# A change to a kernel

A Trainium2 kernel in Tile. Each change is traced through the code before it is run; then its result is given, and at the end why.

## The inputs

From the reference program:

~~~python
D_MODEL = 1024
BATCH = 1
SEQ = 1024
DEPTH = 1
CHUNK = 64
D_PLE = 256
N_MIXERS = 4
D_GROUP = D_MODEL // N_MIXERS
D_MIX = N_MIXERS * D_GROUP
HEAD_DIM = 64
N_GROUP_HEADS = D_GROUP // HEAD_DIM
GMLP_BLOCK = 128
DN_CONV = 4
RW_DECAY_LORA = 64
RW_AAA_LORA = 64
RW_GATE_LORA = 128
RW_LNX_EPS = 64e-5
CONF_CONV = 31
D_FF = 256 * round(8 * D_MODEL / (3 * 256))
FFN_CONV = 3
NORM_EPS = 1e-6
LN_EPS = 1e-5
A_COLS = 2 * D_GROUP
B_COLS = 4 * D_GROUP + 2 * N_GROUP_HEADS
C_COLS = 3 * D_GROUP + RW_DECAY_LORA + RW_AAA_LORA + RW_GATE_LORA
D_COLS = 2 * D_GROUP
D_IN = A_COLS + B_COLS + C_COLS + D_COLS
_first_inputs = first_inputs
_narrow_inputs = first_inputs
MEM_LEN = 256
D_MIX_2 = D_MODEL
SSD_WIDTH = D_MIX_2 // 2
SSD_HEAD_DIM = 64
SSD_HEADS = SSD_WIDTH // SSD_HEAD_DIM
SSD_GROUPS = 2
SSD_HEADS_PER_GROUP = SSD_HEADS // SSD_GROUPS
SSD_STATE = 128
SSD_CONV = 4
SSD_CHUNK = 128
SSD_XBC = SSD_WIDTH + 2 * SSD_GROUPS * SSD_STATE
S5_WIDTH = D_MIX_2 // 4
def setup_inputs(seed=0):
    out = dict(first_inputs(seed))
    for name, value in second_inputs(seed + 1).items():
        if name != "x":
            out[name + "_2"] = value
    return out
def setup_inputs(seed=0):
    import zlib
    import numpy as np
    out = dict(_drawn_inputs(seed))
    spreads = {}
    factors = {}
    for name, (base, spread) in spreads.items():
        noise = np.random.default_rng([zlib.crc32(name.encode()), seed]).standard_normal(out[name].shape)
        drawn = base * np.exp(spread * noise) if base else spread * noise
        out[name] = jnp.asarray(drawn.astype(out[name].dtype))
    for name, factor in factors.items():
        out[name] = (out[name] * factor).astype(out[name].dtype)
    return out
~~~

## The kernel

This version passes the check below. Parts that the changes do not touch are left out, as marked.

~~~python
import math
from contextlib import ExitStack
import numpy as np
import concourse.bass as bass
import concourse.tile as tile
from concourse import mybir
from concourse._compat import with_exitstack
DT = mybir.dt
F32 = DT.float32
F32R = DT.float32r
I32 = DT.int32
AF = mybir.ActivationFunctionType
ALU = mybir.AluOpType
AX = mybir.AxisListType
PSUM = bass.MemoryType.PSUM
DRAM = bass.MemoryType.DRAM
P = 128
T = 1024
D = 1024
KD = D // P
HALF = 512
Q = 256
NQ = T // Q
DFF = 2816
NF = DFF // P
ALPHA = 2.0 ** 0.25
# ... lines 27 to 34 stand in the diff
    ("lnx_g", 2), ("lnx_b", 2), ("dn_cw", 24), ("dn_o_g", 1), ("cf_cw", 62),
    ("cf_b", 2), ("cf_g", 2), ("cf_lb", 2), ("ffn_cw", 66), ("bs", 4),
    ("sd_cw", 32), ("sd_cb", 8), ("sd_nw", 4), ("s5_gb", 2), ("rg_cw", 8), ("rg_cb", 2), ("rg_ba", 2),
    ("rg_bx", 2), ("rg_lam", 2), ("ln1_g", 8), ("ln1_b", 8), ("ln2_g", 8), ("ln2_b", 8),
# ... lines 39 to 67 left out
class Emit:
    def __init__(self, ctx, tc, a, out, dbg=None):
        self.ctx, self.tc, self.nc = ctx, tc, tc.nc
        self.a, self.out = a, out
        self.dbg = dbg or {}
        self.n = 0
        self.turn = {}
# ... lines 75 to 82 stand in the diff
        return self.t(self.psp, [P, HALF], f"bank{banks[n % len(banks)]}")
    def early(self, off=200000):
        return self.tc.high_priority(off)
    def setup(self):
        nc, tc, ctx = self.nc, self.tc, self.ctx
        cp = self.cp = ctx.enter_context(tc.tile_pool(name="const", bufs=1))
        self.psp = ctx.enter_context(tc.tile_pool(name="psum", bufs=1, space=PSUM))
        self.dram = ctx.enter_context(tc.tile_pool(name="scratch", bufs=1, space=DRAM))
        self.col_t = self.t(cp, [P, NCOL], "cols")
        with self.early(300000):
# ... lines 93 to 96 left out
        self.sp = ctx.enter_context(tc.tile_pool(name="small", bufs=2))
    def k(self, name, n=None):
        if name == "ident":
            name, n = "ident4", P
        o = KOFF[name]
        return self.cst[:, o:o + (n or dict(CST)[name])]
    def col(self, name, i):
        o = COFF[name] + i
        return self.col_t[:, o:o + 1]
    def colr(self, name):
        o = COFF[name]
        return self.col_t[:, o:o + dict(COLS)[name]]
# ... lines 109 to 121 stand in the diff
            nc.vector.tensor_sub(lo[:, :n], raw[:, :n], hi[:, :n].bitcast(F32))
        return hi[:, :n], lo[:, :n]
    def mm3(self, ps, wh, wl, xh, xl, first, last, swap=False):
        mm = self.nc.tensor.matmul
        if not swap:
            mm(ps, lhsT=wh, rhs=xh, start=first, stop=False)
            mm(ps, lhsT=wh, rhs=xl, start=False, stop=False)
            mm(ps, lhsT=wl, rhs=xh, start=False, stop=last)
        else:
            mm(ps, lhsT=xh, rhs=wh, start=first, stop=False)
            mm(ps, lhsT=xh, rhs=wl, start=False, stop=False)
            mm(ps, lhsT=xl, rhs=wh, start=False, stop=last)
    def split(self, hi, lo, x):
        self.nc.scalar.copy(hi, x)
        self.nc.vector.tensor_sub(lo, x, hi.bitcast(F32))
    def rsqrt(self, v, n, pool=None, tag="rs"):
        nc = self.nc
        sp = pool or self.sp
# ... lines 140 to 144 left out
        for _ in range(3):
# ... lines 146 to 150 left out
        ps = self.psum(kind)
# ... lines 152 to 156 left out
        ps = self.psum(kind)
# ... lines 158 to 162 left out
    def expneg(self, x, n, sp, tag, pw=3, th=None, e=None):
# ... lines 164 to 166 left out
        nc.scalar.activation(th, x, AF.Tanh, scale=0.5 / 2 ** pw)
# ... lines 168 to 172 left out
        for _ in range(pw):
# ... lines 174 to 213 left out
        ps = self.bcast_tok(r, 4)
# ... lines 215 to 222 left out
    def rms_next(self, hf, acc, g, ks=range(KD)):
# ... lines 224 to 227 left out
    def gemm(self, unit, act, sink, kd=KD):
        wh, wl = unit
        wh = wh.rearrange("p (k n) -> p k n", k=kd)
        wl = wl.rearrange("p (k n) -> p k n", k=kd)
        for hf in range(2):
# ... lines 233 to 237 left out
    def phase1(self, mc):
        nc, tc = self.nc, self.tc
        with ExitStack() as st:
            hp = st.enter_context(tc.tile_pool(name="hn", bufs=1, reuse_waits="tile"))
            self.open_rstd(hp)
            act = [(self.t(hp, [P, KD, HALF], f"hi{h}", F32R), self.t(hp, [P, KD, HALF], f"lo{h}", F32R)) for h in range(2)]
            with tc.tile_pool(name="xin", bufs=1) as xp, tc.tile_pool(name="xt", bufs=2) as xt:
                one = self.t(xp, [P, 1], "one")
                nc.vector.memset(one, 1.0)
                un, xs = [], []
# ... lines 248 to 269 left out
            zp = st.enter_context(tc.tile_pool(name="zp", bufs=2, reuse_waits="tile"))
            cfp = st.enter_context(tc.tile_pool(name="cfp", bufs=1, reuse_waits="tile"))
            self.rwkv_setup(mc)
            h2 = self.proj_d(un, act, cfp, zp)
            with tc.tile_pool(name="gm", bufs=1, reuse_waits="tile") as gm:
# ... lines 275 to 299 left out
    def proj_a(self, act, cfp, zp):
# ... lines 301 to 304 left out
        for m, (dst, nw) in enumerate(((u2, 264), (v2, 256))):
            un = [self.wload(self.a["w_u" if m == 0 else "w_v"][kk], 4 * nw) for kk in range(2)]
            un = [(h.rearrange("p (k n) -> p k n", k=4), l.rearrange("p (k n) -> p k n", k=4)) for h, l in un]
            for tt in range(8):
                hf, o = tt // 4, (tt % 4) * P
                ps = self.psum("mm")
                for k in range(KD):
                    wh, wl = un[k // 4]
# ... lines 313 to 327 left out
        nc.scalar.activation(s, s, AF.Tanh, scale=math.sqrt(2.0 / math.pi))
        nc.vector.scalar_tensor_tensor(out, s, 1.0, x, op0=ALU.add, op1=ALU.mult)
    def gmlp(self, u2, v2, cfp, zp):
# ... lines 331 to 346 left out
        for q in range(4):
            sl = v2[:, 2 * q:2 * q + 2]
            nc.vector.tensor_mul(sl, sl, vgb[:, 0].unsqueeze(1).to_broadcast([P, 2, Q]))
            nc.vector.tensor_add(sl, sl, vgb[:, 1].unsqueeze(1).to_broadcast([P, 2, Q]))
        for h in range(4):
            ps = self.psum("s")
            pv = ps.rearrange("p (n d) -> p n d", n=8)
# ... lines 354 to 360 left out
                    nc.tensor.transpose(ps[:, i * P:(i + 1) * P], u2[:, hf * 4 + i, j * P:(j + 1) * P], self.k("ident"))
# ... lines 362 to 407 left out
    def conformer(self, h2, cfp, zp):
# ... lines 409 to 415 left out
        for hf in range(2):
            sl = slice(hf * HALF, (hf + 1) * HALF)
# ... lines 418 to 439 left out
    def derive(self):
        nc, cp = self.nc, self.cp
        def aff(name, mul, add):
            src = self.colr(name)
# ... lines 444 to 470 left out
    def inverse(self, nts, ip, n):
# ... lines 472 to 493 left out
        for dst, src, sc in ((x, xl, scr[0]), (xt, xlt, scr[1])):
# ... lines 495 to 517 left out
        ps = self.psum("inv")[:, :Q].rearrange("p (h n) -> p h n", h=8)
# ... lines 519 to 523 left out
        ps = self.psum("inv")[:, :Q].rearrange("p (h n) -> p h n", h=8)
# ... lines 525 to 531 left out
        for c in range(2):
# ... lines 533 to 537 left out
            nc.scalar.copy(y[64:128], ps[64:128, :Q].rearrange("p (h n) -> p h n", h=4))
            ps = self.psum("inv")
# ... lines 540 to 557 left out
    def rwkv_a(self, c, rp, lp):
        nc = self.nc
        V, A, G, PE = nc.vector, nc.scalar, nc.gpsimd, nc.tensor
        ident = self.k("ident")
        pm = self.t(rp, [P, 8, P], "rwpm", bufs=2)
        nc.sync.dma_start(pm, self.zc[:, :, c * P:(c + 1) * P].rearrange("k p t -> p k t"))
        r, k, v = pm[:, 0:2], pm[:, 2:4], pm[:, 4:6]
# ... lines 565 to 571 stand in the diff
        thw = tmp()
        for j in range(2):
            A.activation(thw[:, j], ps[:, 0, j], AF.Tanh, scale=0.5, bias=self.hw0[:, j:j + 1])
        ps = bank()
# ... lines 576 to 580 left out
        for j in range(2):
            A.activation(tha[:, j], ps[:, 0, j], AF.Tanh, scale=0.5, bias=self.ha0[:, j:j + 1])
        gate = self.t(lp, [P, 2, P], "rwgate")
        A.copy(gate, ps[:, 1])
# ... lines 585 to 587 left out
        A.activation(q, u, AF.Copy, scale=_cosh[3], bias=_cosh[2])
        V.tensor_mul(q, q, u)
        V.scalar_tensor_tensor(q, q, _cosh[1], u, op0=ALU.add, op1=ALU.mult)
        s = tmp()
        A.activation(s, u, AF.Copy, scale=_sinh[2], bias=_sinh[1])
        V.tensor_mul(s, s, u)
        V.scalar_tensor_tensor(s, s, _sinh[0], thw, op0=ALU.add, op1=ALU.mult)
        w = tmp()
        V.scalar_tensor_tensor(w, q, _cosh[0], s, op0=ALU.add, op1=ALU.subtract)
        wi = tmp()
        V.scalar_tensor_tensor(wi, q, _cosh[0], s, op0=ALU.add, op1=ALU.add)
# ... lines 599 to 609 left out
        kp = tmp()
# ... lines 611 to 615 left out
        ar = self.t(lp, [P, 2, 2, P], "rwar")
        V.tensor_mul(ar[:, :, 0], kkr, E[:, :, 0:P])
        V.tensor_mul(ar[:, :, 1], r, E[:, :, 1:P + 1])
        kh = self.t(rp, [P, 2, P], "rwkh")
        V.tensor_mul(kh, kp, Ei)
        bh = self.t(rp, [P, 2, P], "rwbh")
        V.scalar_tensor_tensor(bh, tha, 1.0, kkr, op0=ALU.add, op1=ALU.mult)
# ... lines 623 to 626 left out
        V.tensor_mul(rk, r, kp)
        ps = bank()
# ... lines 629 to 634 left out
        V.reciprocal(d2, d2)
        V.tensor_mul(bh, bh, d2)
        bv = self.t(lp, [P, 2, P], "rwbv")
        V.tensor_mul(bv, ps[:, 0], v)
        ps = bank()
        for j in range(2):
            PE.transpose(ps[:, 0, j], v[:, j], ident)
        for j in range(2):
            PE.matmul(ps[:, 1, j], lhsT=kh[:, j], rhs=dg[:, j], start=True, stop=True)
        vk = self.t(lp, [P, 2, 2, P], "rwvk")
        A.copy(vk, ps)
        bhT = self.t(lp, [P, 2, P], "rwbhT")
        ps = bank()
        for j in range(2):
            PE.matmul(ps[:, 0, j], lhsT=bh[:, j], rhs=dg[:, j], start=True, stop=True)
        A.copy(bhT, ps[:, 0])
        mp = self.cst[:, KOFF["strT"]:KOFF["strT"] + 2 * P].rearrange("p (a n) -> p a n", a=2)
        m4 = self.t(lp, [P, 4, 2, 2, P], "rwm4")
# ... lines 653 to 659 stand in the diff
            for n, cs in ((P, slice(64, P)), (64, slice(0, 64))):
                V.tensor_mul(m4[0:n, h, :, :, cs], ps[0:n, :, :, cs], mp[0:n, :, cs].unsqueeze(1).to_broadcast([n, 2, 2, 64]))
        return gate, ec, ar, bv, bhT, vk, m4
    def rwkv_c(self, parts, xt, yp, yy):
        nc = self.nc
        V, A, PE = nc.vector, nc.scalar, nc.tensor
        gate, ec, ar, bv, bhT, vk, m4 = parts
# ... lines 667 to 670 left out
        def read(a, w, x):
            ps = self.psum("cr")
            for j in range(2):
                PE.matmul(ps[:, j * P:(j + 1) * P], lhsT=ar[:, j, a], rhs=self.S[:, j], start=True, stop=False)
                for h in (2 * j, 2 * j + 1):
                    hs = slice(h * 64, (h + 1) * 64)
# ... lines 677 to 680 left out
        A.copy(r0, read(0, [m4[:, :, 0, 0]], [vT]))
        ps = self.psum("cr")
# ... lines 683 to 694 left out
    def dn_setup(self, keep, pool):
        nc = self.nc
        V, A = nc.vector, nc.scalar
        def sc(tag, n=32):
            return self.t(pool, [P, n], tag)
        def kp(tag, n=32):
            return self.t(keep, [P, n], tag)
        al = sc("dnal")
# ... lines 703 to 712 left out
        V.tensor_scalar(be, be, 0.5, 0.5, op0=ALU.mult, op1=ALU.add)
        ps = self.psum("ad")
# ... lines 715 to 736 left out
    def deltanet_a(self, c, rp, lp):
        nc = self.nc
        V, A, PE = nc.vector, nc.scalar, nc.tensor
        ident = self.k("ident")
# ... lines 741 to 750 left out
        ps = self.psum("ad")
# ... lines 752 to 768 left out
        ps = self.psum("ad")
# ... lines 770 to 777 left out
        at, nt = (self.t(lp, [P, 4, P], z) for z in ("dnat", "dnnt"))
        ps = self.psum("ad")
# ... lines 780 to 795 left out
    def deltanet_c(self, c, parts, xt, yp, ot):
        nc = self.nc
        V, A, PE = nc.vector, nc.scalar, nc.tensor
        kq, gt, d2b, oq, khT, vb, at, _ = parts
# ... lines 800 to 803 left out
        ps = self.psum("cd")
# ... lines 805 to 810 left out
        ps = self.psum("cd")
# ... lines 812 to 814 left out
        vh = self.t(yp, [P, Q], "dnvh")
        V.tensor_mul(h4(vh), h4(ps[:, :Q]), bc(d2b))
        ps = self.psum("cd")
# ... lines 818 to 833 left out
    def heads_out(self, c, ra, da, y8, yp):
        nc = self.nc
        V, A, PE = nc.vector, nc.scalar, nc.tensor
# ... lines 837 to 845 left out
        V.tensor_reduce(va, sq, axis=AX.X, op=ALU.add)
# ... lines 847 to 852 left out
        V.tensor_tensor(y8, y8, rs.unsqueeze(2).to_broadcast([P, 8, 64]), op=ALU.mult)
        ps = self.psum("ho").rearrange("p (j t) -> p j t", j=4)
        yf = y8.rearrange("p (j e) d -> p j (e d)", e=2)
        for j in range(4):
            PE.transpose(ps[:, j], yf[:, j], self.k("ident"))
        yo = self.t(yp, [P, 4, P], "yo")
        for j in range(2):
            A.activation(yo[:, 2 + j], ps[:, j], AF.Identity, scale=self.col("lnx_g", j), bias=self.col("lnx_b", j))
# ... lines 861 to 863 left out
        nc.sync.dma_start(self.od[2:6, :, c * P:(c + 1) * P].rearrange("k p t -> p k t"), yo)
    def mixers1(self):
        tc = self.tc
        with ExitStack() as st:
# ... lines 868 to 877 stand in the diff
                y8 = self.t(yp, [P, 8, 64], "y8", bufs=2)
                self.rwkv_c(ra, xt, yp, y8[:, 0:4])
                self.deltanet_c(c, da, xt, yp, y8[:, 4:8])
                with self.early(500):
                    self.heads_out(c, ra, da, y8, yp)
            for c in range(T // P):
                lp = lps[c % len(lps)]
                ra = self.rwkv_a(c, rp, lp)
                with self.early(2000):
                    da = self.deltanet_a(c, rp, lp)
                with self.early(200):
                    xt = self.inverse((ra[6][:, :, 1, 0], da[7]), ip, c)
# ... lines 890 to 900 stand in the diff
        if not isinstance(srcs, list):
            srcs = [srcs[i] for i in range(srcs.shape[0])]
        if not isinstance(group, tuple):
            group = (group,) * -(-len(srcs) // group)
        ends = np.cumsum(group)
        for g, e in zip(ends - group, ends):
            un = [(n, srcs[n] if isinstance(srcs[n], tuple) else self.wload(srcs[n], kd * P)) for n in range(g, min(e, len(srcs)))]
            un = [(n, h.rearrange("p (k n) -> p k n", k=kd), l.rearrange("p (k n) -> p k n", k=kd)) for n, (h, l) in un]
            for hf in range(2):
                for n, wh, wl in un:
                    ps = self.psum(kind)
                    for k in range(kd):
                        self.mm3(ps, wh[:, k], wl[:, k], act[hf][0][:, k], act[hf][1][:, k], k == 0, k == kd - 1)
                    with self.early(100000):
                        sink(n, hf, ps)
    def gemm_lag(self, srcs, act, sink, lag, extra):
        un = {}
        N = srcs.shape[0]
        for i in range(N + lag):
            for n, hf in ((i, 0), (i - lag, 1)):
                if not 0 <= n < N:
                    continue
                if hf == 0:
                    o = n % (3 + extra) < 3
                    un[n] = [v.rearrange("p (k n) -> p k n", k=KD) for v in self.wload(srcs[n], KD * P, None if o else self.x4)]
                wh, wl = un[n]
                ps = self.psum("l1" if hf else "mm")
                for k in range(KD):
                    self.mm3(ps, wh[:, k], wl[:, k], act[hf][0][:, k], act[hf][1][:, k], k == 0, k == KD - 1)
                with self.early(100000):
                    sink(n, hf, ps)
    def open_mid(self):
        self.wp = self.ctx.enter_context(self.tc.tile_pool(name="wts", bufs=3, reuse_waits="tile"))
        hp = self.ctx.enter_context(self.tc.tile_pool(name="mid", bufs=1, reuse_waits="tile"))
# ... lines 935 to 939 left out
    def wout1(self):
        nc, tc = self.nc, self.tc
        with tc.tile_pool(name="wo", bufs=4, side="right", reuse_waits="tile") as wp:
# ... lines 943 to 956 left out
    def ffn(self, fp):
        nc = self.nc
        V, A = nc.vector, nc.scalar
        blocks = [(0, 2)] + [(f, 4) for f in range(2, NF, 4)]
        sx = ExitStack()
        sp = sx.enter_context(self.tc.tile_pool(name="s5m", bufs=1, side="right", reuse_waits="tile"))
        for fi, (ft, nf) in enumerate(blocks):
# ... lines 964 to 969 left out
            if last:
                sx.close()
                np_ = sx.enter_context(self.tc.tile_pool(name="nacc", bufs=1, side="right", reuse_waits="tile"))
# ... lines 973 to 1028 left out
    def ple(self, fp):
        nc = self.nc
        V, A = nc.vector, nc.scalar
        ph = self.t(fp, [P, 2, T], "phi", F32R, bufs=1)
        pl = self.t(fp, [P, 2, T], "plo", F32R, bufs=1)
        for k in range(2):
            for hf in range(2):
                sl = slice(hf * HALF, (hf + 1) * HALF)
                x = self.t(fp, [P, HALF], "t2k", bufs=4)
                nc.sync.dma_start(x, self.a["pT"][k, :, sl])
                self.split(ph[:, k, sl], pl[:, k, sl], x)
        acc = self.accs(fp)
        wp = [None, None]
        def sink(n, hf, ps):
            if n % 4 == 0 and hf == 0:
                w = self.wload(self.a["w_pp"][n // 4], 1024)
                wp[n // 4] = [v.rearrange("p (k n) -> p k n", k=2) for v in w]
            wh, wl = wp[n // 4]
# ... lines 1047 to 1049 left out
            sl = slice(hf * HALF, (hf + 1) * HALF)
            ns = slice(n % 4 * P, (n % 4 + 1) * P)
            ps2 = self.psum("s")
            for k in range(2):
                self.mm3(ps2, wh[:, k, ns], wl[:, k, ns], ph[:, k, sl], pl[:, k, sl], k == 0, k == 1)
# ... lines 1055 to 1058 left out
                self.rms_next(hf, acc[hf], "fin_g")
                for k in range(KD):
                    x = self.h[hf][:, k]
                    V.scalar_tensor_tensor(x, x, self.col("fin_g", k), self.rb[hf], op0=ALU.mult, op1=ALU.mult)
# ... lines 1063 to 1095 stand in the diff
        act = self.act
        for hf in range(2):
            nc.sync.dma_start(self.hd[hf], self.h[hf])
# ... lines 1099 to 1105 left out
        def pool(st, name, bufs):
            return st.enter_context(tc.tile_pool(name=name, bufs=bufs, side="right", reuse_waits="tile"))
        zs = ExitStack()
        zp = pool(zs, "z2", 2)
        with ExitStack() as st:
            s5 = pool(st, "s5", 1)
            rg = pool(st, "rg", 1)
# ... lines 1113 to 1118 left out
            self.s5(s5)
# ... lines 1120 to 1132 left out
            def zgemm(m, nw):
                un = [self.wload(self.a["w_z0" if m == 0 else "w_z1"][kk], 4 * nw) for kk in range(2)]
                un = [(h.rearrange("p (k n) -> p k n", k=4), l.rearrange("p (k n) -> p k n", k=4)) for h, l in un]
                for tt in range(8):
                    hf, o = tt // 4, (tt % 4) * P
                    ps = self.psum("mm")
                    for k in range(KD):
                        wh, wl = un[k // 4]
# ... lines 1141 to 1153 left out
            with tc.tile_pool(name="sdt", bufs=1, side="right", reuse_waits="tile") as tp:
# ... lines 1155 to 1175 left out
        with ExitStack() as st:
            sd = pool(st, "sd", 2)
            zgemm(1, 256)
            for j in range(2):
                for hf in range(2):
                    y = self.t(sd, [P, HALF], "sdxe")
                    nc.sync.dma_start(y.rearrange("p (s k) -> p s k", s=8), self.y5[j, :, :, hf * 64:(hf + 1) * 64])
                    hi, lo = (v[:, 4 + j].rearrange("p (k s) -> p s k", s=8) for v in act[hf])
# ... lines 1184 to 1189 left out
        hf = sl.start // HALF
        s = slice(sl.start - hf * HALF, sl.stop - hf * HALF)
        self.split(self.act[hf][0][:, k, s], self.act[hf][1][:, k, s], x)
    def rglru(self, xr, gr, big, rg):
        nc = self.nc
        V, A, PE, G = nc.vector, nc.scalar, nc.tensor, nc.gpsimd
# ... lines 1196 to 1202 left out
        sp = self.softplus(self.nlam, 2, self.sp, "rgsp")
# ... lines 1204 to 1208 left out
        for j in range(2):
# ... lines 1210 to 1213 left out
            for hf in range(2):
                sl = slice(hf * HALF, (hf + 1) * HALF)
# ... lines 1216 to 1238 left out
            for hf in range(2):
                sl = slice(hf * HALF, (hf + 1) * HALF)
# ... lines 1241 to 1243 left out
    def s5_setup(self, sp):
        nc = self.nc
        V, A, PE, G = nc.vector, nc.scalar, nc.tensor, nc.gpsimd
        NG = 16
# ... lines 1248 to 1251 left out
        def sm(tag):
# ... lines 1253 to 1302 left out
        A.activation(t, t, AF.Tanh, scale=0.5)
# ... lines 1304 to 1309 left out
        V.tensor_scalar(big, big, 0.25, None, op0=ALU.is_gt)
# ... lines 1311 to 1343 left out
        un = self.t(sp, [P, 2, NG], "s5un")
        b8 = sm("s5b8")
        V.tensor_scalar(b8, b, 8.0, None, op0=ALU.mult)
        sn, cs, _ = sincos(b8)
# ... lines 1348 to 1350 left out
        V.tensor_scalar(a8, a, 8.0, None, op0=ALU.mult)
# ... lines 1352 to 1371 left out
        ds = self.t(sp, [P, NG], "s5ds")
# ... lines 1373 to 1382 left out
    def s5_matrices(self, sp, g0, n, small):
        nc = self.nc
        V, A, PE, G = nc.vector, nc.scalar, nc.tensor, nc.gpsimd
        pw, un, bb, cx, ds = small
# ... lines 1387 to 1403 left out
        for g in range(g0, g0 + n):
            big = self.t(sp, [P, 9, 16], "s5big")
            for z in range(2):
# ... lines 1407 to 1416 left out
                x1, x2 = (cx[:, 0, g], cx[:, 1, g]) if z == 0 else (cx[:, 1, g], cx[:, 0, g])
# ... lines 1418 to 1428 left out
                    V.scalar_tensor_tensor(tl[:, P:P + 16], self.k("ident")[0:16, 0:16], ds[0:16, g:g + 1], tl[:, P:P + 16],
                                           op0=ALU.mult, op1=ALU.add)
# ... lines 1431 to 1434 left out
    def s5(self, sp):
        nc = self.nc
        V, A, PE, G = nc.vector, nc.scalar, nc.tensor, nc.gpsimd
# ... lines 1438 to 1467 left out
        y5 = self.t(sp, [P, 2, 8, P], "s5ug")
# ... lines 1469 to 1472 left out
        for hf in range(2):
# ... lines 1474 to 1490 left out
        V, A, PE, G = nc.vector, nc.scalar, nc.tensor, nc.gpsimd
# ... lines 1492 to 1499 left out
        ps = self.psum("rg")
# ... lines 1501 to 1508 left out
    def ssd(self, sp):
        nc = self.nc
        V, A, PE, G = nc.vector, nc.scalar, nc.tensor, nc.gpsimd
        ident = self.k("ident")
        dt, w0, e = self.sd_dt, self.sd_w0, self.sd_e
        eA, cd, ds = (e[:, o:o + 64].rearrange("p (c h) -> p c h", c=8) for o in (0, 64, 128))
# ... lines 1515 to 1521 left out
        for c in range(8):
# ... lines 1523 to 1581 left out
            for i in range(4):
                hi, lo = (v[:, i, o:o + P] for v in self.act[hf])
# ... lines 1584 to 1586 left out
    def x4(self, z, shape=(P, T)):
        return self.t(self.lp, shape, f"x4{z}", F32R, bufs=4)
    def x2(self, shape=(P, HALF), dt=F32):
        return self.t(self.lp, shape, "x2", dt, bufs=7)
    def y2(self, z, shape=(P, HALF)):
        return self.t(self.xs, shape, f"y2{z}", bufs=3)
    def ln_sink(self, g, b):
        nc = self.nc
        V, A, PE = nc.vector, nc.scalar, nc.tensor
        acc = {}
        def sink(n, hf, ps):
            new = self.x2 if hf else lambda: self.y2(1)
            if n == 0:
                acc[hf] = [self.x2() if hf else self.y2(0) for _ in range(3)]
            sh, s1, s2 = acc[hf]
            x = self.h[hf][:, n]
            r = new()
            nc.sync.dma_start(r, self.hd[hf, :, n])
            V.scalar_tensor_tensor(x, r, ALPHA, ps, op0=ALU.mult, op1=ALU.add)
            if n == 0:
                pm = self.psum("s")
                PE.matmul(pm, lhsT=self.k("ones"), rhs=x, start=True, stop=True)
                A.activation(sh, pm, AF.Copy, scale=1.0 / P)
            V.tensor_sub(x, x, sh)
            sq = new() if n else s2
            A.activation(sq, x, AF.Square)
            if 0 < n < KD - 1:
                V.tensor_add(s1, self.h[hf][:, 0] if n == 1 else s1, x)
                V.tensor_add(s2, s2, sq)
            elif n:
                with self.early(50000):
                    self.norm_ln(hf, [s1, x], [s2, sq], new(), g, b)
        return sink
    def norm_ln(self, hf, s1, s2, rb, g, b):
        nc = self.nc
        V, A = nc.vector, nc.scalar
# ... lines 1623 to 1625 left out
        V.tensor_scalar(m, p1, -1.0 / D, None, op0=ALU.mult)
        V.tensor_mul(v, m, m)
        V.scalar_tensor_tensor(v, p2, 1.0 / D, v, op0=ALU.mult, op1=ALU.subtract)
# ... lines 1629 to 1631 left out
        A.copy(rb, self.bcast_tok(r, 4))
        for k in range(KD):
# ... lines 1634 to 1636 left out
            A.activation(x, x, AF.Identity, scale=self.col(g, k), bias=self.col(b, k))
            self.split(self.act[hf][0][:, k], self.act[hf][1][:, k], x)
    def attend(self):
        nc, tc = self.nc, self.tc
        V, A, PE = nc.vector, nc.scalar, nc.tensor
        self.xs, self.lp = (self.ctx.enter_context(tc.tile_pool(name=z, bufs=1, side="right", reuse_waits="tile")) for z in ("xs", "late"))
# ... lines 1643 to 1702 stand in the diff
        for fb in range(8):
            fa = []
            for i in range(4):
                fa.append((self.x4(0), self.x4(1)))
            def sink(n, hf, ps, fa=fa):
                sl = slice(hf * HALF, (hf + 1) * HALF)
                x = self.y2(1)
                A.activation(x, ps, AF.Relu)
                V.tensor_mul(x, x, x)
                self.split(fa[n][0][:, sl], fa[n][1][:, sl], x)
            if fb == 0:
                self.gemm_lag(self.a["w_m1"][0:4], self.act, sink, 2, 0)
# ... lines 1715 to 1718 left out
            for u in range(4):
                wh, wl = self.wload(self.a["w_m2"][fb, u], 1024)
                wh = wh.rearrange("p (f n) -> p f n", f=4)
                wl = wl.rearrange("p (f n) -> p f n", f=4)
                for hf in range(2):
                    for dd in range(2):
                        d = u * 2 + dd
                        ps = self.psum("mm")
                        for i in range(4):
                            ns, tk = slice(dd * P, (dd + 1) * P), slice(hf * HALF, (hf + 1) * HALF)
# ... lines 1729 to 1733 left out
    def mlp_last(self, fa):
        nc = self.nc
        V, A, PE = nc.vector, nc.scalar, nc.tensor
# ... lines 1737 to 1741 left out
        for i in range(4):
            if i == 1:
                with self.early():
                    raw = self.t(self.wp, [P, 1056], "wraw")[:, :D]
# ... lines 1746 to 1751 left out
        for ts in ((0, 1), (2,), (3,), (4,), (5,), (6,), (7,)):
            ps = {(t, z): self.psum("ml") for t in ts for z in range(2)}
            ix = [(i, t, z) for i in range(4) for t in ts for z in range(2)]
            for i, t, z in ix if len(ts) > 1 else sorted(ix, key=lambda v: v[2]):
                tk, ns = slice(t * P, (t + 1) * P), slice(z * HALF, (z + 1) * HALF)
                self.mm3(ps[t, z], w[i][0][:, ns], w[i][1][:, ns], fa[i][0][:, tk], fa[i][1][:, tk], i == 0, i == 3, swap=True)
                if i == 0:
                    hf, o = t // 4, (t % 4) * P
                    for k in range(4):
                        PE.matmul(ps[t, z][:, k * P:(k + 1) * P], lhsT=self.h[hf][:, 4 * z + k, o:o + P], rhs=self.k("ident"),
                                  start=False, stop=False)
            for t in ts:
                st = self.t(self.sp, [P, 32], "rsu")[:, :12].rearrange("p (z s) -> p z s", z=2)
                with self.early(1000):
                    for z in range(2):
                        V.bn_stats(st[:, z], ps[t, z])
                    mv = self.t(self.sp, [P, 2], "xmx")
                    V.bn_aggr(mv, st)
                    va = self.t(self.sp, [P, 2], "xsm")[:, :1]
                    V.tensor_scalar(va, mv[:, 1:2], 1e-5, None, op0=ALU.add)
                    r = self.rsqrt(va, 1)
                    m = self.t(self.sp, [P, 2], "xsm")[:, :1]
                    V.scalar_tensor_tensor(m, mv[:, 0:1], -1.0, r, op0=ALU.mult, op1=ALU.mult)
                for z in range(2):
                    x = self.y2(z)
                    A.activation(x, ps[t, z], AF.Identity, scale=r, bias=m)
# ... lines 1778 to 1781 left out
def tile_two_blocks(ctx, tc, a, out, dbg=None):
    e = Emit(ctx, tc, a, out, dbg)
    e.full = dbg is None
# ... lines 1785 to 1791 stand in the diff
    e.s5_r8 = e.t(e.cp, [P, 16], "s5r8")
    def show():
        for hf in range(2):
            tc.nc.sync.dma_start(out[:, :, hf * HALF:(hf + 1) * HALF], e.h[hf])
    if dbg in ("o2",):
        e.open_mid()
        with tc.tile_pool(name="xx", bufs=1, side="right") as xp:
            for hf in range(2):
                tc.nc.sync.dma_start(e.h[hf], a["x2"][hf])
                for k in range(KD):
                    e.split(e.act[hf][0][:, k], e.act[hf][1][:, k], e.h[hf][:, k])
        e.phase2()
        for hf in range(2):
# ... lines 1805 to 1807 left out
    with tc.tile_pool(name="mc", bufs=1) as mc:
        with tc.tile_pool(name="wts1", bufs=3, reuse_waits="tile") as e.wp:
            e.phase1(mc)
        e.mixers1()
    if dbg == "o1":
        tc.nc.sync.dma_start(out, e.od.rearrange("k p t -> p k t"))
# ... lines 1814 to 1816 left out
    with tc.tile_pool(name="ffn", bufs=2, side="right", reuse_waits="tile") as fp:
        e.ffn(fp)
    with tc.tile_pool(name="ple", bufs=2, side="right", reuse_waits="tile") as fp:
# ... lines 1820 to 1829 left out
def _blocks(w, cols, kparts=1):
    K, N = w.shape
    kd = K // P
    b = w.reshape(kd, P, N // cols, cols).transpose(2, 1, 0, 3)
    if kparts > 1:
        b = b.reshape(N // cols, P, kparts, kd // kparts, cols).transpose(0, 2, 1, 3, 4)
        return np.ascontiguousarray(b).reshape(N // cols * kparts, P, -1)
    return np.ascontiguousarray(b).reshape(N // cols, P, -1)
def _lay_out(i):
# ... lines 1839 to 1841 left out
    a["xT"] = np.ascontiguousarray(x.T.reshape(KD, P, 2, HALF).transpose(2, 1, 0, 3))
    w = i["w_in"][0]
    wa, wb, wc, wd = w[:, :512], w[:, 512:1544], w[:, 1544:2568], w[:, 2568:]
    a["w_d"] = _blocks(np.concatenate([wd[:, 256:384], wd[:, 0:128], wd[:, 384:512], wd[:, 128:256]], 1), P)
    a["w_u"] = _blocks(np.concatenate([wa[:, :256], wb[:, 1024:]], 1), 264, 2)
    a["w_v"] = _blocks(wa[:, 256:], 256, 2)
    a["w_c"] = _blocks(wc, P)
    a["w_b"] = _blocks(wb[:, :1024], P)
    a["w_o"] = _blocks(i["w_out"][0], P)
    a["w_fg"] = _blocks(i["w_ffn_gate"][0], P)
    a["w_fu"] = _blocks(i["w_ffn_up"][0], P)
    wd = i["w_ffn_down"][0].reshape(NF, P, D)
    a["w_fd"] = wd[2:].reshape(5, 4, P, 4, 256).transpose(0, 3, 2, 1, 4).reshape(5, 4, P, 1024)
    a["w_fd2"] = wd[:2].reshape(2, P, 2, 512).transpose(2, 1, 0, 3).reshape(2, P, 1024)
    a["w_pg"] = _blocks(i["w_ple_gate"][0], P)
    a["w_pp"] = _blocks(i["w_ple_proj"][0], 512)
    a["pT"] = i["p"][0, 0].T.reshape(2, P, T)
    w = i["w_in_2"][0]
    z, xbc, dt, u5, xg = w[:, :512], w[:, 512:1536], w[:, 1536:1544], w[:, 1544:1800], w[:, 1800:]
    a["w_x"] = _blocks(xbc, P)
    a["w_z0"] = _blocks(np.concatenate([z[:, :256], dt], 1), 264, 2)
    a["w_z1"] = _blocks(z[:, 256:], 256, 2)
# ... lines 1864 to 1873 stand in the diff
    a["w_m2l"] = i["mlp_w2_2"][0][28 * P:].reshape(4, P, D)
    a["ln3"] = np.stack([i["ln3_g_2"][0], i["ln3_b_2"][0]])
    a["rg_w"] = np.stack([i["rg_wa_2"][0], i["rg_wx_2"][0]])
    lam = np.stack([i["s5_lam_re_2"][0].T, i["s5_lam_im_2"][0].T], 1)
# ... lines 1878 to 1881 left out
    cr, ci = (i[f"s5_c_{r}_2"][0].transpose(2, 0, 1) for r in ("re", "im"))
    a["s5_c"] = np.concatenate([np.stack([cr, ci], 1), np.stack([ci, cr], 1)], 0)
    a["s5_ds"] = np.tile(i["s5_d_2"][0].reshape(16, 16).T, (8, 1))
    a["s5_gw"] = i["s5_glu_w_2"][0].reshape(2, P, 256).transpose(1, 0, 2)
# ... lines 1886 to 1888 left out
    c = {
        "mix_g": i["norm_mix_g"][0], "ffn_g": i["norm_ffn_g"][0], "ple_g": i["norm_ple_g"][0], "fin_g": i["final_norm_g"],
        "rw_mu": i["rw_mu"][0], "rw_w0": i["rw_w0"][0], "rw_a0": i["rw_a0"][0], "rw_k_k": i["rw_k_k"][0], "rw_k_a": i["rw_k_a"][0],
        "rw_r_k": i["rw_r_k"][0].reshape(-1), "lnx_g": i["rw_lnx_g"][0], "lnx_b": i["rw_lnx_b"][0],
        "dn_cw": i["dn_conv_w"][0].reshape(-1), "dn_o_g": np.tile(i["dn_o_g"][0], 2), "cf_cw": i["cf_conv_w"][0].reshape(-1),
        "cf_b": i["cf_conv_b"][0], "cf_g": i["cf_ln_g"][0], "cf_lb": i["cf_ln_b"][0], "ffn_cw": i["ffn_conv_w"][0].reshape(-1),
        "bs": i["gmlp_b_s"][0].reshape(-1),
        "sd_cw": i["ssd_conv_w_2"][0].reshape(-1), "sd_cb": i["ssd_conv_b_2"][0], "sd_nw": i["ssd_norm_w_2"][0],
        "s5_gb": i["s5_glu_b_2"][0], "rg_cw": i["rg_conv_w_2"][0].reshape(-1), "rg_cb": i["rg_conv_b_2"][0],
        "rg_ba": i["rg_ba_2"][0].reshape(-1), "rg_bx": i["rg_bx_2"][0].reshape(-1), "rg_lam": i["rg_lambda_2"][0],
        "ln1_g": i["ln1_g_2"][0], "ln1_b": i["ln1_b_2"][0], "ln2_g": i["ln2_g_2"][0], "ln2_b": i["ln2_b_2"][0],
# ... lines 1900 to 1924 left out
~~~

## The check

Each version is built for the chip and then run in the instruction-level simulator with its race detector on. The run must end, and the outputs must be finite and agree with the reference within bounds. A version can fail by a data race, a semaphore race, a deadlock, NaN or inf, wrong values, a read of memory that it has not written, or a refusal by the build. The simulator fills memory that was never written with NaN and refuses most reads of bytes that still belong to an earlier tile. Tile gives a tile its slot at its first write; tiles of one tag take their slots in the order in which the code first writes them, while other ready work may be reordered; a deadlock over slots is found when the kernel is built.

## Change 1, to the kernel above

~~~diff
--- before.py
+++ after.py
@@ -27,8 +27,7 @@
 K0 = 2.0 ** 56
 CW = math.exp(-0.5) / 2.0
 KAPPA = math.exp(-CW)
-LEAD = 4
-KVC = 2
+LEAD = 2
 COLS = [
     ("mix_g", 8), ("ffn_g", 8), ("ple_g", 8), ("fin_g", 8), ("rw_mu", 8),
     ("rw_w0", 2), ("rw_a0", 2), ("rw_k_k", 2), ("rw_k_a", 2), ("rw_r_k", 2),
@@ -75,8 +74,8 @@
     def t(self, pool, shape, tag, dt=F32, **kw):
         self.n += 1
         return pool.tile(list(shape), dt, tag=tag, name=f"{tag}_{self.n}", **kw)
-    RINGS = {"mm": "01", "l1": "4567", "s": "23", "cf": "45", "ar": "23", "as": "0", "at": "3", "ad": "4", "inv": "56", "cr": "72", "cd": "1", "ho": "2", "kv": "0", "wo": "04",
-             "s5": "34567", "s5m": "67", "dn": "0145", "ml": "234567", "rg": "2", "sa": "34", "sb": "562", "so": "7", "sc": "23", "pv": "45", "tp": "67"}
+    RINGS = {"mm": "01", "l1": "4567", "s": "23", "cf": "45", "ar": "23", "ad": "4", "inv": "56", "cr": "7", "cd": "1", "ho": "2", "kv": "0", "wo": "04",
+             "s5": "34567", "s5m": "67", "dn": "0145", "ml": "234567", "rg": "2", "sa": "34", "sb": "562", "so": "7", "sc": "0123", "tp": "67"}
     def psum(self, kind):
         banks = self.RINGS[kind]
         n = self.turn[kind] = self.turn.get(kind, -1) + 1
@@ -109,13 +108,13 @@
     def row(self, name):
         o = ROFF[name]
         return self.row_t[:, o:o + dict(ROWS)[name]]
-    def wload(self, src, n, new=None):
+    def wload(self, src, n, new=None, width=1056):
         nc = self.nc
         with self.early():
-            raw = self.t(self.wp, [P, 1056], "wraw")
+            raw = self.t(self.wp, [P, width], "wraw")
             nc.sync.dma_start(raw[:, :n], src)
             if new is None:
-                hi, lo = (self.t(self.wp, [P, 1056], z, F32R) for z in ("whi", "wlo"))
+                hi, lo = (self.t(self.wp, [P, width], z, F32R) for z in ("whi", "wlo"))
             else:
                 hi, lo = new(0), new(1)
             nc.scalar.copy(hi[:, :n], raw[:, :n])
@@ -565,7 +564,7 @@
         def tmp():
             return self.t(rp, [P, 2, P], "rwt", bufs=7)
         def bank():
-            return self.psum("ar" if c < 4 else "as").rearrange("p (z j t) -> p z j t", z=2, j=2)
+            return self.psum("ar").rearrange("p (z j t) -> p z j t", z=2, j=2)
         ps = bank()
         for j in range(2):
             PE.matmul(ps[:, 0, j], lhsT=self.rw_wa[0:64, j * P:(j + 1) * P], rhs=pm[0:64, 6], start=True, stop=True)
@@ -653,7 +652,7 @@
         G.memset(m4.rearrange("p h b a n -> p (h b a) n")[64:128, :, 0:64], 0.0)
         for h in range(4):
             j, R = h // 2, slice(64 * (h % 2), 64 * (h % 2) + 64)
-            ps = self.psum("ar" if c < 4 else "at").rearrange("p (b a n) -> p b a n", b=2, a=2)
+            ps = self.psum("ar").rearrange("p (b a n) -> p b a n", b=2, a=2)
             for b, lh in enumerate((kh, bh)):
                 PE.matmul(ps[:, b, :, 64:128], lhsT=lh[R, j], rhs=ar[R, j, :, 64:128], start=True, stop=True)
                 PE.matmul(ps[0:64, b, :, 0:64], lhsT=lh[R, j, 0:64], rhs=ar[R, j, :, 0:64], start=True, stop=True)
@@ -868,10 +867,11 @@
             def pool(name, bufs, **kw):
                 return st.enter_context(tc.tile_pool(name=name, bufs=bufs, reuse_waits="tile", **kw))
             rp = pool("rp", 1)
-            lps = [pool(f"lp{i}", 1) for i in (2, 0, 1)]
-            lps = [lps[1], lps[2], lps[0]]
+            lps = [pool(f"lp{i}", 1) for i in range(LEAD + 1)]
             ip = pool("ip", 2)
             yp = pool("yp", 1)
+            self.wp = pool("kv", 2, side="right")
+            fill = self.kv(self.wp) if self.full else iter(())
             todo = []
             def close():
                 c, ra, da, xt = todo.pop(0)
@@ -890,11 +890,7 @@
                 todo.append((c, ra, da, xt))
                 if len(todo) > LEAD:
                     close()
-                if c == KVC:
-                    with tc.tile_pool(name="kv", bufs=2, side="right", reuse_waits="tile") as self.wp:
-                        if self.full:
-                            self.kv(self.wp)
-                    lps += [pool(f"lp{i}", 1, side="right") for i in (3, 4)]
+                next(fill, None)
             while todo:
                 close()
     def gemm_group(self, srcs, act, sink, kd=KD, group=3, kind="mm"):
@@ -1063,33 +1059,50 @@
         self.gemm_group(self.a["w_pg"], self.act, sink, group=(2, 2, 2, 2))
     def kv(self, kp):
         nc = self.nc
-        if True:
-            mh = self.t(kp, [P, KD, Q], "memh", F32R, bufs=1)
-            ml = self.t(kp, [P, KD, Q], "meml", F32R, bufs=1)
-            for k in range(KD):
-                x = self.t(kp, [P, Q], "memx")
-                nc.sync.dma_start(x, self.a["memT"][:, k])
-                self.split(mh[:, k], ml[:, k], x)
-            for n in range(8):
-                wh, wl = self.wload(self.a["w_k"][n], KD * P)
+        mh = self.t(kp, [P, KD, Q], "memh", F32R, bufs=1)
+        ml = self.t(kp, [P, KD, Q], "meml", F32R, bufs=1)
+        for k in range(0, KD, 2):
+            x = self.t(kp, [P, 2, Q], "kvy")
+            nc.sync.dma_start(x, self.a["memT"][:, k:k + 2])
+            self.split(mh[:, k:k + 2], ml[:, k:k + 2], x)
+        def head(w, h):
+            hi, lo = (self.t(kp, [P, 2, Q], z, F32R, bufs=1) for z in ("kvh", "kvl"))
+            for e in range(2):
+                wh, wl = self.wload(self.a[w][2 * h + e], D, width=D)
                 ps = self.psum("kv")[:, :Q]
                 for k in range(KD):
                     ks = slice(k * P, (k + 1) * P)
                     self.mm3(ps, wh[:, ks], wl[:, ks], mh[:, k], ml[:, k], k == 0, k == KD - 1)
-                y = self.t(kp, [P, Q], "kvy")
+                self.split(hi[:, e], lo[:, e], ps)
+            return hi, lo
+        for h in range(4):
+            yield
+            hi, lo = head("w_k", h)
+            un = [self.wload(self.a["w_q"][2 * h + e], D, width=D) for e in range(2)]
+            for d in range(0, KD, 2):
+                ps = self.psum("kv").rearrange("p (a m) -> p a m", a=2)
+                for a in range(2):
+                    ds = slice((d + a) * P, (d + a + 1) * P)
+                    for e in range(2):
+                        self.mm3(ps[:, a], un[e][0][:, ds], un[e][1][:, ds], hi[:, e], lo[:, e], e == 0, e == 1)
+                y = self.t(kp, [P, 2, Q], "kvy")
                 nc.scalar.copy(y, ps)
-                nc.sync.dma_start(self.kd[n], y)
-            for n in range(4):
-                un = [self.wload(self.a["w_vv"][2 * n + kk], 4 * Q) for kk in range(2)]
-                for m in range(2):
-                    ps = self.psum("kv")[:, :Q]
-                    for k in range(KD):
-                        wh, wl = un[k // 4]
-                        ks, ms = slice(k % 4 * Q, (k % 4 + 1) * Q), slice(m * P, (m + 1) * P)
-                        self.mm3(ps, wh[:, ks], wl[:, ks], mh[:, k, ms], ml[:, k, ms], k == 0, k == KD - 1, swap=True)
-                    y = self.t(kp, [P, Q], "kvy")
+                nc.sync.dma_start(self.gd[h // 2, :, d:d + 2, h % 2 * Q:(h % 2 + 1) * Q], y)
+        for h in range(4):
+            yield
+            hi, lo = head("w_vv", h)
+            un = [self.wload(self.a["w_xo"][2 * h + e], D, width=D) for e in range(2)]
+            for m in range(2):
+                ms = slice(m * P, (m + 1) * P)
+                for z in range(2):
+                    zs = slice(z * HALF, (z + 1) * HALF)
+                    ps = self.psum("kv")
+                    for e in range(2):
+                        self.mm3(ps, hi[:, e, ms], lo[:, e, ms], un[e][0][:, zs], un[e][1][:, zs], e == 0, e == 1)
+                    y = self.t(kp, [P, HALF], "kvy")
                     nc.scalar.copy(y, ps)
-                    nc.sync.dma_start(self.vd[m, :, n * Q:(n + 1) * Q], y)
+                    nc.sync.dma_start(self.vwd[4 * z:4 * z + 4, :, (2 * h + m) * P:(2 * h + m + 1) * P].rearrange("n p c -> p n c"),
+                                      y.rearrange("p (n c) -> p n c", n=4))
     def phase2(self):
         nc, tc = self.nc, self.tc
         V, A, G = nc.vector, nc.scalar, nc.gpsimd
@@ -1643,60 +1656,39 @@
         self.gemm_lag(self.a["w_o2"], self.act, self.ln_sink("ln1_g", "ln1_b"), 4, 3)
         for hf in range(2):
             nc.sync.dma_start(self.hd[hf], self.h[hf])
-        for hf, h in [(hf, h) for hf in range(2) for h in range(4)]:
-            kr = self.y2(0, (P, 2, Q))
-            nc.sync.dma_start(kr, self.kd[2 * h:2 * h + 2].rearrange("k p m -> p k m"))
-            kh, kl = (self.x2((P, 2, Q), F32R) for _ in range(2))
-            self.split(kh, kl, kr)
-            vr = self.y2(0, (P, 2, Q))
-            nc.sync.dma_start(vr, self.vd[:, :, h * Q:(h + 1) * Q].rearrange("k p m -> p k m"))
-            vh, vl = (self.x2((P, 2, Q), F32R) for _ in range(2))
-            self.split(vh, vl, vr)
-            qh, ql = (self.x4(0, (P, 2, HALF)) for _ in range(2))
-            for n in range(2):
-                wh, wl = (v.rearrange("p (k n) -> p k n", k=KD) for v in self.wload(self.a["w_q"][2 * h + n], KD * P))
-                ps = self.psum("mm")
+        for hp in range(2):
+            un = [self.wload(self.gd[hp, :, 2 * b:2 * b + 2].rearrange("p k n -> p (k n)"), D, self.x4 if hp == 0 or b == 3 else None)
+                  for b in range(4)]
+            un = [[v.rearrange("p (k n) -> p k n", k=2) for v in u] for u in un]
+            for t in range(8):
+                hf, ls = t // 4, slice(t % 4 * P, (t % 4 + 1) * P)
+                ah, al = self.act[hf]
+                ps = self.psum("sc")
                 for k in range(KD):
-                    self.mm3(ps, wh[:, k], wl[:, k], self.act[hf][0][:, k], self.act[hf][1][:, k], k == 0, k == KD - 1)
+                    wh, wl = (v[:, k % 2] for v in un[k // 2])
+                    self.mm3(ps, wh, wl, ah[:, k, ls], al[:, k, ls], k == 0, k == KD - 1, swap=True)
+                ps = ps.rearrange("p (a m) -> p a m", a=2)
                 with self.early(100000):
-                    A.copy(qh[:, n], ps)
-                    V.tensor_sub(ql[:, n], ps, qh[:, n].bitcast(F32))
-            pt = [self.x4(1, (P, 2, HALF)) for _ in range(2)]
-            for l2 in range(2):
-                ps = self.psum("sc").rearrange("p (a m) -> p a m", a=2)
-                for a in range(2):
-                    ls = slice((2 * l2 + a) * P, (2 * l2 + a + 1) * P)
-                    for k in range(2):
-                        PE.matmul(ps[:, a], lhsT=qh[:, k, ls], rhs=kh[:, k], start=k == 0, stop=False)
-                        PE.matmul(ps[:, a], lhsT=qh[:, k, ls], rhs=kl[:, k], start=False, stop=False)
-                        PE.matmul(ps[:, a], lhsT=ql[:, k, ls], rhs=kh[:, k], start=False, stop=k == 1)
-                mx = self.t(self.sp, [P, 2], "xmx")
-                V.tensor_reduce(mx, ps, axis=AX.X, op=ALU.max)
-                V.tensor_scalar(mx, mx, -1.0 / 16, None, op0=ALU.mult)
-                pr = self.y2(1, (P, 2, Q))
-                sm = self.t(self.sp, [P, 2], "xsm")
-                for a in range(2):
-                    A.activation(pr[:, a], ps[:, a], AF.Exp, scale=1.0 / 16, bias=mx[:, a:a + 1], accum_out=sm[:, a:a + 1])
-                V.reciprocal(sm, sm)
-                for a in range(2):
-                    V.tensor_scalar(pr[:, a], pr[:, a], sm[:, a:a + 1], None, op0=ALU.mult)
-                ps = self.psum("tp").rearrange("p (m l) -> p m l", m=2)
-                for a in range(2):
-                    for m in range(2):
-                        PE.transpose(ps[:, m, a * P:(a + 1) * P], pr[:, a, m * P:(m + 1) * P], self.k("ident"))
-                sl = slice(l2 * Q, (l2 + 1) * Q)
-                A.copy(pt[0][:, :, sl], ps)
-                V.tensor_sub(pt[1][:, :, sl], ps, pt[0][:, :, sl].bitcast(F32))
-            for d in range(2):
-                ps = self.psum("pv")
-                ds_ = slice(d * P, (d + 1) * P)
-                for m in range(2):
-                    self.mm3(ps, vh[:, m, ds_], vl[:, m, ds_], pt[0][:, m], pt[1][:, m], m == 0, m == 1)
-                A.copy(self.h[hf][:, 2 * h + d], ps)
-            if h == 3:
-                for k in range(KD):
-                    self.split(self.act[hf][0][:, k], self.act[hf][1][:, k], self.h[hf][:, k])
-        self.gemm_lag(self.a["w_xo"], self.act, self.ln_sink("ln2_g", "ln2_b"), 5, 3)
+                    mx = self.t(self.sp, [P, 2], "xmx")
+                    V.tensor_reduce(mx, ps, axis=AX.X, op=ALU.max)
+                    V.tensor_scalar(mx, mx, -1.0 / 16, None, op0=ALU.mult)
+                    pr = self.y2(1, (P, 2, Q))
+                    sm = self.t(self.sp, [P, 2], "xsm")
+                    for a in range(2):
+                        A.activation(pr[:, a], ps[:, a], AF.Exp, scale=1.0 / 16, bias=mx[:, a:a + 1], accum_out=sm[:, a:a + 1])
+                    V.reciprocal(sm, sm)
+                    for a in range(2):
+                        V.tensor_scalar(pr[:, a], pr[:, a], sm[:, a:a + 1], None, op0=ALU.mult)
+                pt = self.psum("tp").rearrange("p (k l) -> p k l", k=4)
+                for k in range(4):
+                    PE.transpose(pt[:, k], pr[:, k // 2, k % 2 * P:(k % 2 + 1) * P], self.k("ident"))
+                with self.early(100000):
+                    if hp == 0:
+                        A.copy(self.h[hf][:, 0:4, ls], pt)
+                    else:
+                        self.split(ah[:, 0:4, ls], al[:, 0:4, ls], self.h[hf][:, 0:4, ls])
+                        self.split(ah[:, 4:8, ls], al[:, 4:8, ls], pt)
+        self.gemm_lag(self.vwd, self.act, self.ln_sink("ln2_g", "ln2_b"), 5, 3)
     def mlp(self):
         nc, tc = self.nc, self.tc
         V, A, PE = nc.vector, nc.scalar, nc.tensor
@@ -1785,7 +1777,7 @@
     e.setup()
     e.derive()
     for n, sh in (("zc", [8, P, T]), ("zb", [8, P, T]), ("zx", [8, P, T]), ("zz", [8, P, HALF]), ("ud", [Q, 8, P]), ("yd", [Q, 8, P]),
-                  ("kd", [8, P, Q]), ("vd", [2, P, D]), ("hd", [2, P, KD, HALF]), ("od", [8, P, T]), ("y5", [2, P, 8, P]),
+                  ("gd", [2, P, KD, HALF]), ("vwd", [8, P, D]), ("hd", [2, P, KD, HALF]), ("od", [8, P, T]), ("y5", [2, P, 8, P]),
                   ("s5m", [P, 16, 7 * P]), ("s5t", [16, 16, 2 * P])):
         setattr(e, n, e.t(e.dram, sh, n))
     e.dt = e.t(e.cp, [P, 8, 8], "dt")
@@ -1864,10 +1856,10 @@
     a["w_5"] = _blocks(u5, P)
     a["w_r"] = _blocks(xg, P)
     a["w_o2"] = _blocks(i["w_out_2"][0], P)
-    a["w_q"] = _blocks(i["xa_wq_2"][0], P)
+    a["w_q"] = i["xa_wq_2"][0].T.reshape(8, P, D)
     a["w_k"] = _blocks(i["xa_wk_2"][0], P)
-    a["w_vv"] = _blocks(i["xa_wv_2"][0], 256, 2)
-    a["w_xo"] = _blocks(i["xa_wo_2"][0], P)
+    a["w_vv"] = _blocks(i["xa_wv_2"][0], P)
+    a["w_xo"] = i["xa_wo_2"][0].reshape(8, P, D)
     a["memT"] = i["mem_2"][0].T.reshape(KD, P, 256).transpose(1, 0, 2)
     a["w_m1"] = _blocks(i["mlp_w1_2"][0], P)
     a["w_m2"] = i["mlp_w2_2"][0][:28 * P].reshape(7, 4, P, 4, 256).transpose(0, 3, 2, 1, 4).reshape(7, 4, P, 1024)
~~~

### Trace

1. Hunks in order.
   - LEAD goes 4 → 2; KVC is gone.
   - RINGS: "as", "at", "sa"-era "pv" go; "cr" is "7"; "sc" is "0123" (banks 0 to 3).
   - `wload` gains `width`; it sizes wraw, whi and wlo.
   - `rwkv_a`: both bank picks use "ar" (banks 2, 3).
   - `mixers1`: three lp pools, a right-hand pool "kv" with bufs 2 held throughout, `fill` a generator, one `next(fill, None)` per chunk.
   - `kv` becomes a generator that writes `gd` and `vwd` in place of `kd` and `vd`.
   - `attend`: scores come from `gd`, the output gemm from `vwd`.
   - DRAM tiles: gd [2,P,KD,HALF], vwd [8,P,D].
   - Host layout of w_q, w_vv and w_xo.

2. LEAD and the lp pools. `lp = lps[c % len(lps)]` now has period 3. `close` runs once `len(todo) > 2`. At c=2 three entries are queued and chunk 0 is closed, so at c=3 pool 0 is reused after its last reader has been issued. At c=7 chunk 5 closes, and `while todo` closes 6 and 7. The code order is consistent with one slot per tag.

3. Space in `mixers1`. Old kv pool: 16384 (memh, meml) + 2048 + 2048 + 3·2·4224 = 45824 bytes beside three lp pools, and later five lp pools. New: 16384 + kvy 4096 + kvh/kvl 4096 + 3·2·4096 = 49152 bytes beside three lp pools. The visible lp tags (rwgate, rwar, rwbv, rwvk, rwbhT, rwm4, dnat, dnnt) already make about 19 KiB a pool, and more tags are in omitted lines. Two former lp pools against 48 KiB is near balance or better; the total cannot be formed here.

4. `wload` width. In kv n = D = 1024 and width = D, so `raw[:, :n]` fits. Elsewhere the default 1056 stands. One tag has one shape inside each pool.

5. Kv algebra, first half. `head("w_k", h)` multiplies block 2h+e as lhsT [128 inputs, 128 dims] by mh[:, k] [128, 256], giving K transposed for dims e of head h: [dims, mem]. With w_q = Wq.T.reshape(8,P,D), `un[e][0][:, ds]` is [dims, 128 inputs], so `ps[:, a]` is (Wq_h K_hᵀ)[inputs, mem]. It is stored at gd[h//2, :, d:d+2, (h%2)·256...]. Groups a=0 and a=1 occupy disjoint halves of bank 0, and a=0 finishes before a=1 starts, so clearing written-bits (as the PSUM page of the Trainium skill describes) does no harm.

6. Kv algebra, second half. `hi[:, e, ms]` is V transposed, [dims, 128 mem]; times w_xo block 2h+e [dims, 512] it gives [mem, 512]. It goes to `vwd[4z:4z+4, :, (2h+m)*P:(2h+m+1)*P]`. Block n of vwd then holds, for k = 2h+m, the 128 output columns n, which is the layout `gemm_lag` unpacks with k=KD. Each head h writes columns 256h to 256h+255 of all eight blocks.

7. Slots in kv. whi has two slots: head uses both in turn, then `un` keeps two, and all earlier readers are issued before. kvh/kvl have one slot; the next head's first write follows the last read in code order. wraw is freed by its own split. No cycle shows. Bank 0 is used by "kv" alone in the printed mixer kinds.

8. Does the generator run to its end? `for c in range(T // P)` has 1024/128 = 8 trips, each with one `next(fill, None)`. Both loops of `kv` begin each trip with `yield`, before the work.
   - Call 1 (c=0): memory load and split, stops at the yield of K head 0.
   - Call 2 (c=1): K head 0, stops before K head 1.
   - Call 3: K head 1. Call 4: K head 2.
   - Call 5 (c=4): K head 3, then stops at the yield of V head 0.
   - Call 6: V head 0. Call 7: V head 1.
   - Call 8 (c=7): V head 2, then stops at the yield of V head 3.

   V head 3 needs a ninth call.

9. Is there a ninth call? After the loop comes `while todo: close()`, and `close` is printed in full: `todo.pop(0)`, y8, `rwkv_c`, `deltanet_c`, `heads_out`. None of these receives `fill`, a local of `mixers1`, and the function ends there, followed by `def gemm_group`. Dropping a suspended generator executes none of its remaining body. So `self.vwd[..., 768:1024]` is never written, for all eight blocks and all 128 partitions.

10. Who reads it? `self.gemm_lag(self.vwd, self.act, ...)` calls `wload(srcs[n], KD * P, ...)`, whose DMA `raw[:, :1024] <- vwd[n]` takes all 1024 columns. From the first unit on, columns 768 to 1023 are unwritten scratch DRAM. `vwd` is a new name, declared only in the list of scratch tiles, and its only writer is `kv`. The matmuls for k = 6 and 7 would take those bytes into every output of the second layer norm. gd, by contrast, is complete: K head 3 ran in call 5.

11. Attend, remaining places. `mm3(..., swap=True)` gives [128 tokens, 512] over eight k from `un[k // 2][..][:, k % 2]`; the pair's heads are the two halves of the bank. Transposes give pt[:, k] with k = 2a+m, matching vwd's order: chunks 0:4 for hp=0, 4:8 for hp=1. Probabilities of hp=0 wait in `self.h`, whose residual was sent to `hd` first. At hp=1 token tile t overwrites only `ls` of act, whose matmul readers come earlier in the code.

12. Slots there. hp=0 takes four x4 pairs, equal to bufs=4; hp=1 takes three whi pairs plus one x4 pair. Code order lets each be released. VectorE's `tensor_sub(lo, pt, hi)` has one PSUM input, which the PSUM page allows.

13. Weighing. Layout, banks and slots hold as far as printed, with space in `mixers1` only estimated. The missing ninth `next` is certain on every schedule: the last quarter of `vwd` columns is read without having been written. The forecast is a failure by that read; its NaN filling would show as NaN downstream if the read itself is not the first report.

Verdict before the run: it reads memory that it has not written, or goes out of bounds (chance of passing: 3 in 100).

### Result

The version produced NaN or inf.

~~~text
NonfiniteError: vwd_26_108 has 32768 nan elements, 25%
~~~

## Trying a fix

Steps 8 to 10 found this: V head 3 needs a ninth call. `vwd_26_108` is that scratch tensor; 32768 is 128 partitions times the missing 256 columns, 25% of one [128, 1024] block read by `wload`. The repair must emit V head 3 too inside the pool's lifetime.

~~~diff
--- before.py
+++ after.py
@@ -892,4 +892,6 @@
                     close()
                 next(fill, None)
+            for _ in fill:
+                pass
             while todo:
                 close()
~~~

The loop after chunk 7 runs V head 3, so all 1024 columns of each `vwd` block are stored before `gemm_lag` reads them. The kv pool is still open and no tile tag or size is added, so the space total stays. Bank 0 and the slots rotate as for the earlier heads. The remaining risk is a wrong value or race in the attention that the NaN stopped short of showing. Chance of passing: 90 in 100.

The patched version passed the check.

The run confirms that the build, the simulator and the bounds accept the change once `fill` is exhausted; the patched version was not run on a chip. The patch cures the fault: V head 3 is now emitted and stores its columns. It gives up only the interleaving of that head with a chunk's trip, placing it before the closes of chunks 6 and 7. With each `yield` at the end of its trip, the eight calls would also emit all eight heads; that form was not run.

## Why change 1 failed

The deciding rule is Python's, not the chip's: a suspended generator runs only as far as it is resumed. The yields and the `next` calls are printed. Before the change `kv` was an ordinary function, run whole by one call. A chip would be harmed: vwd would hold whatever was in DRAM, and the output projection would use it.

The trace in hindsight. The forecast of a failure and its cause were right; the verdict's class, a read of memory not written, was not the one reported, which is NaN or inf. Steps 8 and 9 decided it, and step 10 found the reader.

Step 4 is false: "One tag has one shape inside each pool". In the kv pool "kvy" is `[P, 2, Q]` and also `[P, HALF]`; both hold 2048 bytes per partition, so nothing follows.

Step 13 expected the read refusal first, or NaN "downstream"; the message reports NaN in vwd itself.

Step 3's space balance rested on left-out lp tags, and step 7's claim for bank 0 on printed kinds. The patched version's pass settles the build and simulator doubts about space, slots and layout, for it keeps those lines.

To carry over. When a function that fills a buffer is turned into a generator fed from another loop, count the resumptions against the yields, plus one where work follows the last yield, and follow any shortfall to the bytes its consumer reads.
